# A change to a kernel

A Trainium2 kernel in raw Bass for eight cores. Each change is traced through the code before it is run; then its result is given, and at the end why.

## The reference

~~~python
import jax, jax.numpy as jnp
from jax import lax
import numpy as np
D_MODEL = 1024
BATCH = 4
SEQ = 8192
DEPTH = 1
CHUNK = 64
MIX_WIDTH = D_MODEL
CONV_WIDTH = MIX_WIDTH // 2
CONV_GROUPS = 8
CONV_K = 3
GMLP_WIDTH = MIX_WIDTH - CONV_WIDTH
GMLP_HEADS = 8
GMLP_HEAD_DIM = GMLP_WIDTH // GMLP_HEADS
GMLP_BLOCK = 128
D_FF = 4 * D_MODEL
IN_PROJ = 3 * CONV_WIDTH + 2 * GMLP_WIDTH
EPS = 1e-6
kernel_name = "hybrid_conv_gmlp_parallel_block"
def rmsnorm(x, g):
    xf = x.astype(jnp.float32)
    y = xf * lax.rsqrt(jnp.mean(xf * xf, axis=-1, keepdims=True) + EPS)
    return (y * g.astype(jnp.float32)).astype(x.dtype)
def layernorm(x, g, b):
    xf = x.astype(jnp.float32)
    mu = jnp.mean(xf, axis=-1, keepdims=True)
    xc = xf - mu
    y = xc * lax.rsqrt(jnp.mean(xc * xc, axis=-1, keepdims=True) + EPS)
    return (y * g.astype(jnp.float32) + b.astype(jnp.float32)).astype(x.dtype)
def causal_depthwise_conv(z, w):
    s = z.shape[1]
    zp = jnp.pad(z, ((0, 0), (CONV_K - 1, 0), (0, 0)))
    y = zp[:, 0:s] * w[:, 0]
    for k in range(1, CONV_K):
        y = y + zp[:, k:k + s] * w[:, k]
    return y
def spatial_gating(v, w_s, b_s):
    bsz, s, _ = v.shape
    nb = s // GMLP_BLOCK
    idx = jnp.arange(GMLP_BLOCK)
    mask = (idx[None, :] // CHUNK) <= (idx[:, None] // CHUNK)
    w = jnp.where(mask[None], w_s, jnp.zeros_like(w_s))
    vb = v.reshape(bsz, nb, GMLP_BLOCK, GMLP_HEADS, GMLP_HEAD_DIM)
    out = jnp.einsum('hij,bnjhd->bnihd', w, vb)
    out = out + jnp.transpose(b_s)[None, None, :, :, None]
    return out.reshape(bsz, s, GMLP_WIDTH)
def setup_inputs(seed: int = 0) -> dict:
    key = jax.random.key(seed)
    ks = jax.random.split(key, 16)
    f32 = jnp.float32
    nrm = lambda k, shape, scale: (jax.random.normal(k, shape, f32) * scale)
    return {
        "x": jax.random.normal(ks[0], (BATCH, SEQ, D_MODEL), f32),
        "norm1_g": 1.0 + nrm(ks[1], (DEPTH, D_MODEL), 0.02),
        "w_in": nrm(ks[2], (DEPTH, D_MODEL, IN_PROJ), D_MODEL ** -0.5),
        "conv_w": nrm(ks[3], (DEPTH, CONV_WIDTH, CONV_K), CONV_K ** -0.5),
        "gmlp_ln_g": 1.0 + nrm(ks[4], (DEPTH, GMLP_WIDTH), 0.02),
        "gmlp_ln_b": nrm(ks[5], (DEPTH, GMLP_WIDTH), 0.02),
        "gmlp_ws": nrm(ks[6], (DEPTH, GMLP_HEADS, GMLP_BLOCK, GMLP_BLOCK), GMLP_BLOCK ** -0.5),
        "gmlp_bs": 1.0 + nrm(ks[7], (DEPTH, GMLP_HEADS, GMLP_BLOCK), 0.02),
        "out_norm_conv_g": 1.0 + nrm(ks[8], (DEPTH, CONV_WIDTH), 0.02),
        "out_norm_gmlp_g": 1.0 + nrm(ks[9], (DEPTH, GMLP_WIDTH), 0.02),
        "w_out": nrm(ks[10], (DEPTH, MIX_WIDTH, D_MODEL), MIX_WIDTH ** -0.5),
        "norm2_g": 1.0 + nrm(ks[11], (DEPTH, D_MODEL), 0.02),
        "w_up": nrm(ks[12], (DEPTH, D_MODEL, D_FF), D_MODEL ** -0.5),
        "w_down": nrm(ks[13], (DEPTH, D_FF, D_MODEL), D_FF ** -0.5),
        "final_g": 1.0 + nrm(ks[14], (D_MODEL,), 0.02),
    }
def reference(x, norm1_g, w_in, conv_w, gmlp_ln_g, gmlp_ln_b, gmlp_ws, gmlp_bs,
              out_norm_conv_g, out_norm_gmlp_g, w_out, norm2_g, w_up, w_down, final_g):
    c = CONV_WIDTH
    for l in range(DEPTH):
        h = rmsnorm(x, norm1_g[l])
        p = jnp.einsum('bsd,de->bse', h, w_in[l])
        b_gate = p[..., 0:c]
        c_gate = p[..., c:2 * c]
        xc = p[..., 2 * c:3 * c]
        u = p[..., 3 * c:3 * c + GMLP_WIDTH]
        v = p[..., 3 * c + GMLP_WIDTH:]
        y_a = b_gate * causal_depthwise_conv(c_gate * xc, conv_w[l])
        v = layernorm(v, gmlp_ln_g[l], gmlp_ln_b[l])
        y_b = u * spatial_gating(v, gmlp_ws[l], gmlp_bs[l])
        y = jnp.concatenate([rmsnorm(y_a, out_norm_conv_g[l]),
                             rmsnorm(y_b, out_norm_gmlp_g[l])], axis=-1)
        x = x + jnp.einsum('bse,ed->bsd', y, w_out[l])
        h2 = rmsnorm(x, norm2_g[l])
        a = jax.nn.relu(jnp.einsum('bsd,df->bsf', h2, w_up[l]))
        x = x + jnp.einsum('bsf,fd->bsd', a * a, w_down[l])
    return rmsnorm(x, final_g)
~~~

## The kernel

This version passes the check below. Parts that the changes do not touch are left out, as marked.

~~~python
import contextlib
import random
import numpy as np
import concourse.bass as bass
import concourse.mybir as mybir
from concourse.bass_utils import run_bass_kernel_spmd
F32 = mybir.dt.float32
BF16 = mybir.dt.bfloat16
F16 = mybir.dt.float16
ALU = mybir.AluOpType
AF = mybir.ActivationFunctionType
NCORES = 8
# ... lines 13 to 15 left out
TOK = SEQ * BATCH // NCORES
MT = 512
NMT = TOK // MT
NGRP = NMT // 2
# ... lines 20 to 22 left out
KB = 1024
ENGS = ("pe", "act", "dve", "pool", "sp")
DMA_FIRST, DMA_LAT = 2.3, {"sp": 2.0, "act": 2.0, "pool": 3.5}
class Op:
    __slots__ = ("eng", "fn", "dma_key", "deps", "needs_inc", "sem", "semval", "waits", "idx", "occ", "dur",
# ... lines 28 to 36 left out
    def keys(self):
        return [("ps", id(self))]
# ... lines 39 to 41 left out
    def rearrange(self, *a, **k):
        return Late(self.bank, lambda t: self.fn(t).rearrange(*a, **k))
    def ap(self):
        return self.fn(self.bank.phys)
# ... lines 46 to 48 left out
    def __init__(self, rate=310e3):
        self.rate, self.t, self.work = rate, DMA_FIRST, {"sp": [], "pool": [], "act": []}
# ... lines 51 to 72 left out
class Sched:
# ... lines 74 to 78 left out
    def add(self, eng, fn, reads=(), writes=(), occ=0.1, dur=None, dma_key=None, nbytes=0, key=None, banks=(), margin=0.0,
            packet=1.0, group=None):
        op = Op()
        op.margin, op.packet = margin, packet
        op.eng, op.fn, op.dma_key, op.idx, op.nbytes = eng, fn, dma_key, len(self.ops), nbytes
        op.occ = occ
        op.dur = occ + 0.09 if dur is None else dur
        op.key, op.fixed = op.idx if key is None else key, key is not None
        op.banks = banks
        op.opens = None
        for b in banks:
            if not b.ops:
                op.opens = b
            b.ops.append(op)
            b.left += 1
        op.deps, op.needs_inc, op.sem, op.semval, op.waits = [], False, None, None, []
        deps = {}
        for k in reads:
            for w in self.last_w.get(k, ()):
                deps[id(w)] = w
        for k in writes:
            joins = group is not None and self.groups.get(k, (None, None))[0] == group
            for w in self.groups[k][1] if joins else list(self.last_w.get(k, ())) + self.readers.get(k, []):
                deps[id(w)] = w
        for k in reads:
            self.readers.setdefault(k, []).append(op)
        for k in writes:
            if group is not None and self.groups.get(k, (None, None))[0] == group:
                self.last_w[k].append(op)
                continue
            self.groups[k] = (group, list(self.last_w.get(k, ())) + self.readers.get(k, []))
            self.last_w[k] = [op]
            self.readers[k] = []
        deps.pop(id(op), None)
        op.deps = list(deps.values())
        self.ops.append(op)
        return op
# ... lines 116 to 150 left out
    def replay(self, order, late, lat=0.12):
        t_free = {e: 0.0 for e in ENGS}
        queues, cold, end = Queues(), 3.4, 0.0
        for o in order:
# ... lines 155 to 158 left out
            occ = o.occ
# ... lines 160 to 212 left out
    def place(self, ops, phys, lat=0.12):
# ... lines 214 to 231 left out
        while True:
# ... lines 233 to 261 left out
            occ = op.occ
# ... lines 263 to 286 left out
        keys = []
# ... lines 288 to 307 left out
    def emit(self, eng, e):
        waited = {}
        for op in self.by_eng[eng]:
# ... lines 311 to 321 left out
            if op.dma_key is not None:
# ... lines 323 to 325 left out
class Arena:
    def __init__(self, nc, base):
        self.nc, self.base = nc, base
    def buf(self, name, off, shape, dt):
        esz = 4 if dt == F32 else 2
        n = int(np.prod(shape))
        t = self.nc.alloc_sbuf_tensor_at(name, [128] + list(shape), dt, offset=self.base + off)
        return Buf(t, off, n * esz // shape[0])
# ... lines 334 to 338 left out
    def keys(self, i=0, n=1):
        a = self.off + i * self.stride
        b = self.off + (i + n) * self.stride
        return [("sb", p) for p in range(a // KB, (b + KB - 1) // KB)]
def build_program():
    nc = bass.Bass("TRN2", target_bir_lowering=False)
    S = Sched()
    def din(name, shape):
        return nc.dram_tensor(name, shape, F32, kind="ExternalInput").ap()
    xN = din("xN", [NMT, 4, 128, 1024])
    xT = din("xT", [NMT, 128, 8 * MT])
# ... lines 350 to 352 left out
    bsf_d = din("bsf", [128, 4, 128])
    wst_d = din("wst", [128, 8, 128])
    wv_d = din("wv", [128, 8, 512])
    wcxb_d = din("wcxb", [4, 128, 8 * 3 * 128])
    wu_d = din("wu", [128, 8, 512])
    wo_d = din("wo", [2, 128, 4 * 1024])
    wup_d = din("wup", [16, 128, 2048])
# ... lines 360 to 369 stand in the diff
        ar = Arena(nc, base)
        PS = [es.enter_context(nc.psum_tensor(f"PS{i}", [128, MT], F32)) for i in range(8)]
        PRM = ar.buf("PRM", 0, [NPRM], F32)
        ONESD = ar.buf("ONESD", 256, [128], BF16)
        ONESE = ar.buf("ONESE", 512, [128], BF16)
        ONE1 = ar.buf("ONE1", 768, [64], F16)
        SMALL = ar.buf("SMALL", 1 * KB, [64], F32)
        BIAS = ar.buf("BIAS", 2 * KB, [4, 128], F32)
        WST = ar.buf("WST", 4 * KB, [8, 128], F16)
        EPST = SMALL[:, 0:1]
        LNS, LNR, WMEAN = SMALL[:, 4:8], SMALL[:, 8:12], SMALL[:, 16:24]
        SSX, SS1, SSF = SMALL[:, 36:40], SMALL[:, 40:44], SMALL[:, 48:56]
        o = 6
        WV = ar.buf("WV", o * KB, [8, 512], F16)
        WCXB = [ar.buf(f"WCXB{c}", (o + 8 + 6 * c) * KB, [8, 3, 128], F16) for c in range(4)]
        WU = ar.buf("WU", (o + 32) * KB, [8, 512], F16)
        DUMP = [ar.buf(f"DUMP{i}", (o + 40 + i) * KB, [MT], BF16) for i in range(2)]
        DUMPW = ar.buf("DUMPW", (o + 40) * KB, [2, MT], BF16)
        Z = ar.buf("Z", (o + 42) * KB, [4, 640], F32)
        YA = ar.buf("YA", (o + 52) * KB, [4, MT], F32)
        YB = ar.buf("YB", (o + 60) * KB, [4, MT], F32)
        SQ = [ar.buf(f"SQ{i}", (o + a) * KB, [4, MT], BF16) for i, a in enumerate((78, 68))]
        YN = ar.buf("YN", (o + 68) * KB, [7, 4, MT // 2], F16)
        HT = [ar.buf("HT0", (o + 126) * KB, [8, MT], F16), ar.buf("HT1", (o + 82) * KB, [8, MT], F16)]
# ... lines 394 to 400 stand in the diff
        STC = [ar.buf(f"STC{i}", (o + a) * KB, [4, 3, 128], F32) for i, a in enumerate((134, 142, 182, 166, 174))]
        WO = ar.buf("WO", (o + 166) * KB, [7, 4, MT], F16)
        VH = ar.buf("VH", (o + 194) * KB, [4, MT], F16)
        RU = [ar.buf(f"RU{i}", (o + 8 * i) * KB, [7, 4, 128], F16) for i in range(6)]
        RD = [ar.buf(f"RD{i}", (o + 8 * i) * KB, [8, 512], F16) for i in range(6)]
        A2 = ar.buf("A2", (o + 48) * KB, [8, 7, MT], BF16)
        SN = [ar.buf(f"SN{i}", (o + a) * KB, [3, MT], F32) for i, a in enumerate((104, 142, 182))]
        SN4 = ar.buf("SN4", (o + 110) * KB, [MT], F32)
        DUMPF = ar.buf("DUMPF", (o + 112) * KB, [2, MT], BF16)
        H2 = ar.buf("H2", (o + 114) * KB, [7, 4, MT], F16)
        R = [ar.buf("RA", (o + 150) * KB, [8, MT], F32), ar.buf("RB", (o + 166) * KB, [8, MT], F32)]
        GFR = ar.buf("GFR", (o + 188) * KB, [2, MT], F32)
        assert base + (o + 200) * KB <= nc.sbuf_top
        XH = YB[:, 0, 0:8 * HW].rearrange("p (k j) -> p k j", k=8)
        RSH = YB[:, 1, 0:HW]
        CH = YB[:, 2, 0:4 * HW].rearrange("p (c j) -> p c j", c=4)
        ZH = YB[:, 3, 0:4 * HW].rearrange("p (c j) -> p c j", c=4)
        HQ = [ar.buf("HQ0", (o + 68) * KB, [8, HW], BF16), ar.buf("HQ1", (o + 69) * KB, [8, HW], F16)]
        SQH, HH = HQ[0][:, :, :], HQ[1][:, :, :]
        WSB = [ar.buf(f"WSB{i}", (o + 150 + 2 * i) * KB, [MT], F32) for i in range(3)]
# ... lines 421 to 427 left out
        def nxt(name, n):
            v = rot.get(name, 0)
            rot[name] = (v + 1) % n
            return v
# ... lines 432 to 434 left out
        def pe(bank, mms, reads):
            def fn(e):
                ins = None
                for (o_, l, r, st, sp) in mms:
                    ins = e.matmul(real(o_), lhsT=l, rhs=r, start=st, stop=sp, skip_group_check=True)
                return ins
            occ = sum(max(r.shape[-1], 64) for (_o, _l, r, _s, _p) in mms) / 2370.0
            S.add("pe", fn, reads=reads, writes=bank.keys(), occ=occ, dur=occ + 0.2, banks=[bank])
        def act(out, in_, func, reads, writes, n=MT, **kw):
            aps = sum(1 for v in kw.values() if not isinstance(v, (int, float)))
            S.add("act", lambda e: e.activation(out=out, in_=real(in_), func=func, **kw), reads=reads, writes=writes,
                  occ=(n / 1.2 + 100 + 70 * aps) / 1000, dur=(n / 1.2 + 290 + 70 * aps) / 1000,
                  banks=[in_.bank] if isinstance(in_, Late) else [])
        def dve(fn, reads, writes, n=MT, rate=1, src=None):
            S.add("dve", fn, reads=reads, writes=writes, occ=(n / rate + 90) / 960,
                  dur=(n / rate + 237) / 960, banks=[src.bank] if isinstance(src, Late) else [])
        def tt(out, in0, in1, op, reads, writes, n=MT, rate=1):
            dve(lambda e: e.tensor_tensor(out=out, in0=real(in0), in1=in1, op=op), reads, writes, n, rate, in0)
        def stt(out, in0, scalar, in1, op0, op1, reads, writes, n=MT):
            dve(lambda e: e.scalar_tensor_tensor(out=out, in0=real(in0), scalar=scalar, in1=in1, op0=op0, op1=op1),
                reads, writes, n + 53, 1, in0)
        def scale(ap, col, keys, n):
            dve(lambda e: e.tensor_scalar(out=ap, in0=ap, scalar1=col, scalar2=None, op0=ALU.mult), keys + CONST,
                keys, n, 4)
        def dma(eng, out, in_, reads, writes, dkey, nbytes, key=None, margin=0.5, packet=1.0):
            S.add(eng, lambda e: e.dma_start(out=out, in_=in_), reads=reads, writes=writes, dma_key=dkey,
                  nbytes=nbytes, occ={"sp": 0.6, "act": 0.5, "pool": 1.0}[eng], key=key, margin=margin, packet=packet)
        def rstd(out_ap, bank, n, writes, in_ap=None, reads=None):
            act(out_ap, bank[:, 0:n] if in_ap is None else in_ap, AF.Ln,
                (bank.keys() if reads is None else reads) + ONES, writes, n=n, bias=EPST, scale=1.0)
            act(out_ap, out_ap, AF.Exp, writes, writes, n=n, scale=-0.5)
        def halve(q, n):
            h = n // 2
            tt(q[:, 0:h, :], q[:, 0:h, :], q[:, h:n, :], ALU.add, q.keys(0, n), q.keys(0, h), n=h * MT, rate=2)
        def warm(reads, n):
            bank = bank8()
            pe(bank, [(bank[:, 0:128], ONESD[:, :], ONESD[:, :], True, True)] * n, ONES + reads)
        def stats(src, q, n, ones, rows=2, first=False):
            bank = bank8()
            for j in range(0, n, 2):
                act(q[:, j:j + 2, :], src[:, j:j + 2, :], AF.Square, src.keys(j, 2), q.keys(j, 2), n=2 * MT)
            while n > rows:
                halve(q, n)
                n //= 2
            for i in range(0, n, 2):
                pe(bank, [(bank[:, :], ones[:, :], q[:, j, :], j == 0, j == n - 1) for j in (i, i + 1)],
                   q.keys(i, 2) + ONES)
                if first:
                    warm(q.keys(i, 2), 8 if i + 2 < n else 52)
            return bank
        def first(n=[-1000]):
            n[0] += 1
            return n[0]
        def load_x(m, chain=None):
            b = X[(m + 1) % 3]
            for j in range(4):
                after = [] if chain is None else chain[-3]
                landed = [("landed", "x", m, j)]
                dma("sp" if m < 3 else "pool", rows(b, j), xN[m, j], after, b.keys(2 * j, 2) + landed,
                    ("xl", m < 3, (m + 1) % 3, j),
                    4 * 128 * 2 * MT, key=first() if m < 3 else None, margin=0.5 if m < 2 else 4.0)
                if chain is not None:
                    chain.append(landed)
        def load_first(js):
            for j in js:
                src = xT[0, :, 2 * MT * j:2 * MT * (j + 1)].rearrange("p (k t) -> p k t", k=2)
                dma("sp", X[1][:, 2 * j:2 * j + 2, :], src, [], X[1].keys(2 * j, 2), ("xf", j), 4 * 128 * 2 * MT,
                    key=first())
        def rows(b, s):
            return b[:, 2 * s:2 * s + 2, :].rearrange("p a n -> p (a n)")
        def turn(out, in_, reads, writes, dkey, nbytes, group=None, margin=1.0):
            S.add("sp", lambda e: e.dma_start_transpose(out=out, in_=in_), reads=reads, writes=writes, dma_key=dkey,
                  nbytes=2.6 * nbytes, occ=0.6, margin=margin, packet=0.7, group=group)
        def squares(b, s, dump, acc, key):
            act(dump[:, :, :], b[:, 2 * s:2 * s + 2, :], AF.Square, b.keys(2 * s, 2), dump.keys(0, 2) + [key],
                n=2 * MT + 170, accum_out=acc)
# ... lines 511 to 520 stand in the diff
            for s in range(4):
                squares(b, s, DUMPW, SSX[:, s:s + 1], ("ssx", s))
            keys = [("ssx", s) for s in range(4)]
            rstd_rows(SSX, 4, keys, keys)
        def load_h(m, chain=None):
            h = HT[m % 2]
            for k in range(0, 8, 4):
                landed = [("landed", "h", m, k)]
                dma("pool", h[:, k:k + 4, :], xT[m, :, MT * k:MT * (k + 4)].rearrange("p (k t) -> p k t", k=4),
                    chain[-3] if chain else [], h.keys(k, 4) + landed, ("hl", m % 2, k), 4 * 128 * 4 * MT,
                    key=first() if m == 1 else None, margin=1.0 if m == 1 else 3.0, packet=1.7)
# ... lines 532 to 546 stand in the diff
               out.keys(k0, n), n=n * MT)
        def first_norm(m, bank):
            rs, src = (RS1[0], X[1]) if m == 0 else (RSX, HT[1])
            rstd(rs[:, :], bank, MT, rs.keys())
            for k in range(0, 8, 2):
                normalize(HT[m], src, rs, k, 2)
        def halo():
            act(SQH, XH, AF.Square, YB.keys(0), HQ[0].keys(), n=256)
            bank = bank8()
            pe(bank, [(bank[:, 0:HW], ONESD[:, :], SQH[:, k, :], k == 0, k == 7) for k in range(8)],
               HQ[0].keys() + ONES)
            rstd(RSH, bank, HW, YB.keys(1))
            tt(HH, XH, RSH.unsqueeze(1).broadcast_to([128, 8, HW]), ALU.mult, YB.keys(0, 2), HQ[1].keys(), n=8 * HW)
        def halo_c(c):
            w, bank = WCXB[c], bank8()
            pe(bank, [(bank[:, HW * j:HW * (j + 1)], w[:, k, j, :], HH[:, k, :], k == 0, k == 7)
                      for j in range(2) for k in range(8)], HQ[1].keys() + w.keys(0, 8))
            act(CH[:, c, :], bank[:, 0:HW], AF.Identity, bank.keys(), YB.keys(2), n=HW)
            tt(ZH[:, c, :], bank[:, HW:2 * HW], CH[:, c, :], ALU.mult, bank.keys() + YB.keys(2), YB.keys(3), n=HW)
            dve(lambda e: e.tensor_copy(out=Z[:, c, 126:128], in_=ZH[:, c, HW - 2:HW]), YB.keys(3), Z.keys(c), n=2)
        def stage_v(m):
            h = HT[m % 2]
# ... lines 569 to 578 left out
            act(LNR, LNS, AF.Ln, [("lns", t) for t in range(4)] + CONST, [("lnr",)], n=4, bias=EPST, scale=1.0 / 512.0)
            act(LNR, LNR, AF.Exp, [("lnr",)], [("lnr",)], n=4, scale=-0.5)
            for t in range(4):
                act(VH[:, t, :], banks[t][:, :], AF.Identity, banks[t].keys() + [("lnr",)], VH.keys(t),
                    scale=LNR[:, t:t + 1])
        def stage_conv(m, c):
            h, w = HT[m % 2], WCXB[c]
            bC, bX, bB = bank8(), bank8(), bank8()
            nk = 2 if m < 1 else 4
            for k0 in range(0, 8, nk):
                for j, bank in enumerate((bC, bX, bB)):
                    pe(bank, [(bank[:, :], w[:, k, j, :], h[:, k, :], k == 0, k == 7)
                              for k in range(k0, k0 + nk)], h.keys(k0, nk) + w.keys(k0, nk))
            act(Z[:, c, 128:640], bC[:, :], AF.Identity, bC.keys(), Z.keys(c))
            tt(Z[:, c, 128:640], bX[:, :], Z[:, c, 128:640], ALU.mult, bX.keys() + Z.keys(c), Z.keys(c))
            act(YA[:, c, :], Z[:, c, 128:640], AF.Identity, Z.keys(c) + CONST, YA.keys(c), scale=pcol(CW, 3 * c + 2))
            for i in (1, 0):
                stt(YA[:, c, :], Z[:, c, 126 + i:638 + i], pcol(CW, 3 * c + i), YA[:, c, :], ALU.mult, ALU.add,
                    Z.keys(c) + YA.keys(c) + CONST, YA.keys(c))
            tt(YA[:, c, :], bB[:, :], YA[:, c, :], ALU.mult, bB.keys() + YA.keys(c), YA.keys(c))
            act(Z[:, c, 126:128], Z[:, c, 638:640], AF.Identity, Z.keys(c), Z.keys(c), n=2)
        def stage_su(m, c):
            h = HT[m % 2]
# ... lines 602 to 607 left out
            bias_b = BIAS[:, c, :].unsqueeze(1).broadcast_to([128, 4, 128])
            stt(YB[:, c, :].rearrange("p (t i) -> p t i", t=4), bS[:, :].rearrange("p (t i) -> p t i", t=4),
                pcol(GLN, c), bias_b, ALU.mult, ALU.add, bS.keys() + [("BIAS",)] + CONST, YB.keys(c))
            tt(YB[:, c, :], bU[:, :], YB[:, c, :], ALU.mult, bU.keys() + YB.keys(c), YB.keys(c))
        def y_norm(src, q, quads, rows):
            rs = RS1[SQ.index(q)]
            rstd(rs[:, :], stats(src, q, 4, ONESE, rows), MT, rs.keys())
            for i, quad in enumerate(quads):
                ts = slice(i * MT // 2, (i + 1) * MT // 2)
                tt(YN[:, quad, :, :], src[:, :, ts], rs[:, ts].unsqueeze(1).broadcast_to([128, 4, MT // 2]), ALU.mult,
                   src.keys(0, 4) + rs.keys(), YN.keys(quad), n=2 * MT)
        def out_proj(m):
            x = X[(m + 1) % 3]
            for u in range(2):
                def prod(bank, p, first, last):
                    a, b = p
                    pe(bank, [(bank[:, :], YN[:, b, k, 128 * u:128 * u + 128], WO[:, a, k, :], first and k == 0,
                               last and k == 3) for k in range(4)],
                       YN.keys(b) + WO.keys(a))
                def add(h, d_, bank):
                    j = 2 * (2 * h + u) + d_
                    tt(x[:, j, :], bank[:, :], x[:, j, :], ALU.add, bank.keys() + x.keys(j), x.keys(j))
                winograd(prod, add, 0, 1)
                for h in range(2):
                    s = 2 * h + u
                    squares(x, s, DUMPW if m + 1 < NMT else DUMPF, SS1[:, 2 * u + h:2 * u + h + 1], ("ss1", u, h))
                    dma("sp", x1_d[m, s], rows(x, s), x.keys(2 * s, 2), [("x1", m, s)], ("xs", (m + 1) % 3, s),
# ... lines 635 to 637 left out
                for h in range(2):
                    s = 2 * h + u
                    i, ap, hk = normed_rows(x, s, SS1[:, 2 * u + h:2 * u + h + 1], [("ss1", u, h)])
                    dma("act", h2_d[m, 128 * s:128 * s + 128, :], ap, hk, [("h2d", m, s)], ("hs", i), 2 * 128 * 1024)
        def wsum(p, n):
            tt(p[:, 4, :, :], p[:, 3, :, :], p[:, 2, :, :], ALU.add, p.keys(2, 2), p.keys(4), n=4 * n, rate=2)
            tt(p[:, 3:6:2, :, :], p[:, 0:1, :, :].broadcast_to([128, 2, 4, n]), p[:, 3:5, :, :], ALU.subtract,
               p.keys(0) + p.keys(3, 2), p.keys(3) + p.keys(5), n=8 * n, rate=2)
            tt(p[:, 6, :, :], p[:, 1, :, :], p[:, 5, :, :], ALU.add, p.keys(1) + p.keys(5), p.keys(6), n=4 * n, rate=2)
        def combine(p, dst, src, dkeys, reads, margin):
            i, lkey, skey = dkeys
            dma("pool", p[:, 0:4, :, :], src, reads,
                p.keys(0, 4), lkey, 4 * 128 * 2048, margin=margin, packet=1.7)
# ... lines 651 to 663 stand in the diff
        free = list(range(RG))
        cur = {}
        def load_w(n):
            s, kind = free.pop(0), plan[n]
            if kind[0] == "u":
                b = RU[s]
                dma("sp", b[:, :, :, :], wsu_d[kind[1]].rearrange("p (a k n) -> p a k n", a=7, k=4), [("ws", kind[1])],
# ... lines 671 to 696 stand in the diff
                form(5, 0, 4, ALU.subtract)
                form(3, 0, 3, ALU.subtract)
            else:
                form(6, 1, 5, ALU.add)
            return None
        def tsum(v, kf, n, done=[]):
            tt(v(0, 3, 2), v(1, 3, 1), v(2, 4, 1), ALU.subtract, kf(1) + kf(2) + kf(3), kf(0) + kf(2), n=2 * n, rate=2)
            tt(v(5, 6, 1), v(2, 3, 1), v(1, 2, 1), ALU.subtract, kf(1) + kf(2), kf(5), n=n, rate=2)
            tt(v(6, 7, 1), v(4, 5, 1), v(5, 6, 1), ALU.add, kf(4) + kf(5), kf(6) + done, n=n, rate=2)
        def h2_part(g, h):
            m = 2 * g + h
            for kk in range(2):
                q = ((3, 2), (4, 1))[kk][h]
                turn(H2[:, q, :, :], h2_d[m, :, 512 * kk:512 * kk + 512], [("h2d", m, s) for s in range(4)], h2k(q),
                     ("h2t", q), 2 * 512 * 512, margin=4.0)
                for k in range(4):
                    scale(H2[:, q, k, :], pcol(G2, 4 * kk + k), h2k(q, k), MT)
# ... lines 714 to 719 left out
        def h2k(q, k=None):
            a = H2.off + q * 4 * KB
            return [("sb", p) for p in (range(a // KB, a // KB + 4) if k is None else [a // KB + k])]
        def a2k(q, j):
            return [("sb", (A2.off + (q * 7 + j) * KB) // KB)]
        def load_r(g, s, pace=[]):
            for h in range(2):
                m = 2 * g + h
                dma("pool", rows(R[h], s), x1_d[m, s], [("x1", m, s)] + pace, R[h].keys(2 * s, 2), ("rl", h, s),
                    4 * 128 * 2 * MT, margin=4.0)
        def banks_acd():
            return bank8(), bank8(), bank8()
        def up_unit(q, s):
            bA, bC, bD = banks_acd()
            w = RU[s]
            def prod(bank, p, first, last):
                a, b = p
                pe(bank, [(bank[:, :], w[:, a, k, :], H2[:, b, k, :], first and k == 0, last and k == 3)
                          for k in range(4)], h2k(b) + w.keys(a))
            A, C, Dk = bA.keys(), bC.keys(), bD.keys()
            sn = SN[nxt("sn", 3)]
            def add(i, bank):
                tt(sn[:, i, :], bank[:, :], sn[:, i, :], ALU.add, bank.keys() + sn.keys(i), sn.keys(i))
            def snap(i, bank):
                act(sn[:, i, :], bank[:, :], AF.Identity, bank.keys(), sn.keys(i))
# ... lines 745 to 747 left out
            add(2, bD)
# ... lines 749 to 754 left out
            add(1, bC)
            act(A2[:, q, 3, :], sn[:, 2, :], AF.Square, sn.keys(2), a2k(q, 3))
            prod(bA, P7, False, False)
            add(0, bA)
# ... lines 759 to 761 left out
            stt(A2[:, q, 1:3, :], sn[:, 0:2, :], 0.0, sn[:, 0:2, :], ALU.max, ALU.mult, sn.keys(0, 2),
                a2k(q, 1) + a2k(q, 2), n=2 * MT)
            tsum(lambda i, j, d: A2[:, q, i:j:d, :], lambda j: a2k(q, j), MT, [("up", q)])
        def winograd(prod, add, d1, d2):
            bA, bC, bD = banks_acd()
            prod(bA, P1, True, False)
            add(0, d1, bA)
            prod(bD, P2, True, True)
            add(0, d1, bD)
            prod(bC, P5, True, False)
            add(1, d2, bC)
            prod(bA, P6, False, False)
            add(1, d1, bA)
            prod(bC, P3, False, True)
            add(1, d1, bC)
            prod(bA, P7, False, False)
# ... lines 778 to 784 stand in the diff
            def step(p, w, s):
                a, b = p
                bank = chains[s][p]
                pe(bank, [(bank[:, :], A2[:, q, b, 128 * s:128 * s + 128], w[:, q, :], p in (P1, P2, P5) and q == 0,
                           p in (P2, P3, P4) and q == 7) for q in range(8)],
                   [x for q in range(8) for x in a2k(q, b)] + w.keys(0, 8))
                h, d_ = adds[p]
                b, j = R[h], 2 * s + d_
# ... lines 793 to 805 stand in the diff
                    finish(s)
        def gains(g, s):
            for h in (1, 0):
                squares(R[h], s, DUMPF, SSF[:, 2 * s + h:2 * s + h + 1], ("ssf", s, h))
                rstd_rows(SSF[:, 2 * s + h:2 * s + h + 1], 1, [("ssf", s, h)], [("ssf", s, h)])
        def piece(g, s, after):
            for h in (1, 0):
                b = R[h]
                for d_ in range(2):
                    j = 2 * s + d_
                    stt(b[:, j, :], b[:, j, :], SSF[:, 2 * s + h:2 * s + h + 1], GFR[:, d_, :], ALU.mult, ALU.mult,
                        b.keys(j) + GFR.keys(d_) + [("ssf", s, h)] + after, b.keys(j))
                dma("sp", oN[2 * g + h, s], rows(b, s), b.keys(2 * s, 2), [("out", 2 * g + h, s)], ("os", h, s),
                    4 * 128 * 2 * MT)
        load_first(range(2))
        dma("sp", XH, xh, [], YB.keys(0), ("misc", 4), 128 * KB, key=first())
        dma("sp", PRM[:, :], prm_d, [], [("prm",)], ("misc", 0), 4 * 128 * NPRM, key=first())
        load_first(range(2, 4))
        x0 = X[1]
        gate = [x0.keys(2), x0.keys(4), x0.keys(6)]
        stage = [3, 4, 2, 0, 1]
        def wload(dst, src, name, nbytes):
            landed = [("landed",) + name]
            i = stage.pop(0)
            stage.append(i)
            dma("sp", dst[i], src, gate[-3], STG[i].keys(0, 4) + landed, ("w", i), nbytes, key=first())
            gate.append(landed)
            return i
        def consts(e):
            e.memset(ONESD[:, :], 1.0 / D)
# ... lines 836 to 838 left out
        S.add("dve", consts, writes=[("const0",)], occ=0.6)
# ... lines 840 to 842 left out
        first_norm(0, stats(X[1], XQ[0], 8, ONESD, 8, True))
        def gain(out, in_, col, reads, writes, n):
            dve(lambda e: e.tensor_scalar(out=out, in0=in_, scalar1=col, scalar2=None, op0=ALU.mult),
                reads + CONST, writes, n, 2)
# ... lines 847 to 853 left out
        def load_v(j):
            ks = range(4 * j, 4 * j + 4)
            i = wload([b[:, :, :] for b in STG], wv_d[:, 4 * j:4 * j + 4, :], ("v", j), 1024 * KB)
            for k in ks:
                act(DUMP[k % 2][:, :], STG[i][:, k % 4, :], AF.Identity, STG[i].keys(k % 4),
                    DUMP[k % 2].keys() + [("wm", k)],
                    n=MT + 170, accum_out=WMEAN[:, k:k + 1])
            dve(lambda e: e.tensor_scalar(out=WMEAN[:, 4 * j:4 * j + 4], in0=WMEAN[:, 4 * j:4 * j + 4],
                                          scalar1=-1.0 / 512.0, scalar2=None, op0=ALU.mult),
                [("wm", k) for k in ks], [("wm", k) for k in ks], n=4)
            for k in ks:
                dve(lambda e, k=k: e.tensor_scalar(out=WV[:, k, :], in0=STG[i][:, k % 4, :], scalar1=WMEAN[:, k:k + 1],
                                                   scalar2=pcol(G1, k), op0=ALU.add, op1=ALU.mult),
                    STG[i].keys(k % 4) + [("wm", k)] + CONST, WV.keys(k), n=MT, rate=2)
# ... lines 868 to 873 left out
        after = gate[-3]
        for i, (dst, src) in enumerate(((WSF[0], wst_d[:, 0:4, :]), (WSF[1], wst_d[:, 4:8, :]), (BSF, bsf_d))):
            dma("sp", dst, src, after, WSB[i].keys(), ("misc", i + 1), 256 * KB, key=first())
# ... lines 877 to 880 left out
        load_h(1, gate)
        first_norm(1, stats(HT[1], XQ[1], 8, ONESD, 8))
# ... lines 883 to 887 left out
        def bias():
# ... lines 889 to 895 left out
            tt(BIAS[:, :, :], bank[:, :].rearrange("p (c i) -> p c i", c=4),
               PRM[:, BLN:BLN + 4].unsqueeze(2).broadcast_to([128, 4, 128]), ALU.mult, bank.keys() + CONST, [("BIAS",)])
            tt(BIAS[:, :, :], BIAS[:, :, :], BSF, ALU.add, [("BIAS",)] + WSB[2].keys(), [("BIAS",)])
        def late_loads():
            stage[:] = [0, 1, 2]
            for i, kk, mm in ((0, 0, 0), (1, 1, 0), (2, 1, 1), (3, 0, 1)):
                n = wload([b[:, :, :] for b in STG],
                          wo_d[kk].rearrange("p (k n) -> p k n", k=4)[:, :, MT * mm:MT * (mm + 1)], ("o", i), 1024 * KB)
                for k in range(4):
                    if i < 2:
                        gain(WO[:, i, k, :], STG[n][:, k, :], pcol(GCONV, 4 * kk + k), STG[n].keys(k), [WO.keys(i)[k]], MT)
                    else:
                        act(WO[:, i, k, :], STG[n][:, k, :], AF.Identity, STG[n].keys(k) + CONST, [WO.keys(i)[k]],
                            scale=pcol(GCONV, 4 * kk + k))
            wsum(WO, MT)
            load_x(0, gate)
            load_x(2, gate)
# ... lines 913 to 921 stand in the diff
        def refill(n):
            for _ in range(n):
                if pos["n"] < len(plan):
                    s = load_w(pos["n"])
                    if s is not None:
                        slots.append(s)
                    pos["n"] += 1
        def up(q):
            (s,) = use(1)
# ... lines 931 to 942 stand in the diff
                if m == 0:
                    if c == 1:
                        continue
# ... lines 946 to 952 stand in the diff
            y_norm(YA, SQ[0], (3, 2), 2 if m else 4)
            if last:
# ... lines 955 to 962 stand in the diff
            if m == 0:
                late_loads()
            if m + 2 < NMT:
                x_stats(m + 2)
            y_norm(YB, SQ[1], (4, 1), 2 if m else 4)
            tsum(lambda i, j, d: YN[:, i:j:d, :, :], lambda j: YN.keys(j), 2 * MT)
            if last:
                refill(2)
                up(0)
                up(1)
            else:
                stage_v(m + 1)
# ... lines 975 to 983 stand in the diff
                stage_conv(m + 1, 0)
            if m + 3 < NMT:
                load_x(m + 3)
        dma("pool", GFR[:, :, :].rearrange("p a n -> p (a n)"), gfr_d, [], GFR.keys(0, 2), ("gf",), 4 * 128 * 1024)
        done = None
        for g in range(NGRP):
            for p in range(2):
                for q in range(2 if g == 0 and p == 0 else 0, 8):
                    up(q)
                    if p == 0 and q % 2:
                        if done is not None:
                            piece(g - 1, q // 2, [("up", (1, 3, 5, 7)[q // 2])])
                        if g > 0:
                            load_r(g, q // 2)
                        else:
                            for s_ in ((0, 1), (2,), (3,))[q // 2 - 1]:
                                load_r(g, s_, [("up", q - 2)])
                if p == 1 and g + 1 < NGRP:
                    h2_stage(g + 1)
# ... lines 1003 to 1009 stand in the diff
                    gains(g, s)
        S.schedule(PS)
        dma_keys = S.resolve()
        eng_sems = {e_: es.enter_context(nc.semaphore(f"sem_{e_}")) for e_ in ENGS}
        dma_sems = {k: es.enter_context(nc.semaphore("dma_" + "_".join(str(x) for x in k))) for k in dma_keys}
        S.assign(eng_sems, dma_sems)
        block = es.enter_context(nc.Block())
        @block.tensor
        def _(e):
            S.emit("pe", e)
        @block.scalar
        def _(e):
            S.emit("act", e)
        @block.vector
        def _(e):
            S.emit("dve", e)
        @block.gpsimd
        def _(e):
            S.emit("pool", e)
        @block.sync
        def _(e):
            S.emit("sp", e)
            for k in dma_sems:
                if k[0] == "os":
                    e.wait_ge(dma_sems[k], S.final_dma[k])
    return nc
_CACHE = {}
def _host_inputs(inp):
# ... lines 1038 to 1076 left out
    for c in range(NCORES):
        b, half = c // 2, c % 2
# ... lines 1079 to 1089 left out
def kernel(**inputs):
# ... lines 1091 to 1096 left out
    for c in range(NCORES):
        b, half = c // 2, c % 2
        out[b, half * TOK:(half + 1) * TOK, :] = np.asarray(res.results[c]["oN"]).reshape(TOK, D)
    return out
~~~

## The check

Each version is built for the chip and then run in the instruction-level simulator with its race detector on. The run must end, and the outputs must be finite and agree with the reference within bounds. A version can fail by a data race, a semaphore race, a deadlock, NaN or inf, wrong values, a read of memory that it has not written, or a refusal by the build. The simulator fills memory that was never written with NaN and refuses most reads of bytes that still belong to an earlier tile.

## Change 1, to the kernel above

~~~diff
--- before.py
+++ after.py
@@ -360,10 +360,9 @@
     wdn_d = din("wdn", [2, 4, 128, 4096])
     oN = nc.dram_tensor("oN", [NMT, 4, 128, 1024], F32, kind="ExternalOutput").ap()
     x1_d = nc.dram_tensor("x1_s", [NMT, 4, 128, 1024], F32, kind="Internal").ap()
-    rs_d = nc.dram_tensor("rs_s", [NMT, 1, MT], F32, kind="Internal").ap()
     h2_d = nc.dram_tensor("h2_s", [NMT, MT, 1024], F16, kind="Internal").ap()
     wsu_d = nc.dram_tensor("wsu_s", [16, 128, 3584], F16, kind="Internal").ap()
-    wsd_d = nc.dram_tensor("wsd_s", [2, 7, 128, 8, 512], F16, kind="Internal").ap()
+    wsd_d = nc.dram_tensor("wsd_s", [2, 4, 128, 8, 512], F16, kind="Internal").ap()
     es = contextlib.ExitStack()
     with es:
         base = (nc.sbuf_base + 1023) // 1024 * 1024
@@ -394,7 +393,7 @@
         XQ = [ar.buf(f"XQ{i}", (o + a) * KB, [8, MT], BF16) for i, a in enumerate((126, 90))]
         PREP = [ar.buf(f"PREP{i}", (o + a) * KB, [7, 4, 128], F16) for i, a in enumerate((90, 97))]
         RS1 = [ar.buf(f"RS1{i}", (o + a) * KB, [MT], F32) for i, a in enumerate((78, 68))]
-        HTK = [ar.buf(f"HTK{i}", (o + a) * KB, [2, MT], F16) for i, a in enumerate((106, 108, 198))]
+        HTK = [ar.buf(f"HTK{i}", (o + a) * KB, [2, MT], F16) for i, a in enumerate((104, 106, 108, 198))]
         RSX = ar.buf("RSX", (o + 104) * KB, [MT], F32)
         X = [ar.buf(f"X{i}", (o + a) * KB, [8, MT], F32) for i, a in enumerate((134, 110, 150))]
         STG = [ar.buf(f"STG{i}", (o + a) * KB, [4, MT], F32) for i, a in enumerate((134, 142, 182, 166, 174))]
@@ -511,10 +510,15 @@
         def rstd_rows(ap, n, reads, writes):
             act(ap, ap, AF.Ln, reads + ONES, writes, n=n, bias=EPST, scale=1.0 / D)
             act(ap, ap, AF.Exp, writes, writes, n=n, scale=-0.5)
-        def normed_rows(b, s, col, reads):
-            i = nxt("hth", 3)
-            act(HTK[i][:, :, :], b[:, 2 * s:2 * s + 2, :], AF.Identity, b.keys(2 * s, 2) + reads,
-                HTK[i].keys(0, 2), n=2 * MT, scale=col)
+        def normed_rows(b, s, col, reads, x=False):
+            i = nxt("htx", 2) if x else 2 + nxt("hth", 2)
+            if x:
+                dve(lambda e: e.tensor_scalar(out=HTK[i][:, :, :], in0=b[:, 2 * s:2 * s + 2, :], scalar1=col,
+                                              scalar2=None, op0=ALU.mult),
+                    b.keys(2 * s, 2) + reads, HTK[i].keys(0, 2), n=2 * MT, rate=2)
+            else:
+                act(HTK[i][:, :, :], b[:, 2 * s:2 * s + 2, :], AF.Identity, b.keys(2 * s, 2) + reads,
+                    HTK[i].keys(0, 2), n=2 * MT, scale=col)
             return i, HTK[i][:, :, :].rearrange("p a n -> p (a n)"), HTK[i].keys(0, 2)
         def x_stats(m):
             b = X[(m + 1) % 3]
@@ -532,15 +536,10 @@
                 if chain is not None:
                     chain.append(landed)
         def x_norm(m):
-            h = HT[m % 2]
-            S.add("sp", lambda e: e.dma_start(out=rs_d[m, 0, :].rearrange("(s p) -> p s", s=4), in_=SSX,
-                                              allow_slow_non_contiguous=True),
-                  reads=[("ssx", s) for s in range(4)], writes=[("rsd", m)], dma_key=("rss",), nbytes=64 * KB, occ=0.6,
-                  margin=1.0)
-            dma("sp", RSX[:, :], rs_d[m].broadcast_to([128, MT]), [("rsd", m)], RSX.keys(), ("rsl",), 256 * KB,
-                margin=1.0)
-            for k in range(0, 8, 2):
-                normalize(h, h, RSX, k, 2)
+            b, h = X[(m + 1) % 3], HT[m % 2]
+            for s in range(4):
+                i, ap, keys = normed_rows(b, s, SSX[:, s:s + 1], [("ssx", s)], True)
+                turn(h[:, :, 128 * s:128 * s + 128], ap, keys, h.keys(0, 8), ("xt", i), 2 * 128 * 1024, group=("ht", m))
         def normalize(out, src, rs, k0, n):
             tt(out[:, k0:k0 + n, :], src[:, k0:k0 + n, :],
                rs[:, :].unsqueeze(1).broadcast_to([128, n, MT]), ALU.mult, src.keys(k0, n) + rs.keys(),
@@ -651,13 +650,13 @@
             wsum(p, 128)
             dma("sp", dst, p[:, :, :, :], p.keys(0, 7), [("ws", i)], skey, 2 * 128 * 3584, packet=1.4)
         def prep(i, n):
-            if i < 16:
-                dst = wsu_d[i].rearrange("p (a k n) -> p a k n", a=7, k=4)
-                src = wup_d[i].rearrange("p (a k n) -> p a k n", a=4, k=4)
-            else:
-                dst = wsd_d[0, :, :, i - 16, :].rearrange("a p (k n) -> p a k n", k=4)
-                src = wdn_d[0, :, :, 512 * (i - 16):512 * (i - 15)].rearrange("a p (k n) -> p a k n", k=4)
-            combine(PREP[n], dst, src, (i, ("pl", n), ("ps", n)), WO.keys(3) if i < 2 else [], 5.0)
+            combine(PREP[n], wsu_d[i].rearrange("p (a k n) -> p a k n", a=7, k=4),
+                    wup_d[i].rearrange("p (a k n) -> p a k n", a=4, k=4), (i, ("pl", n), ("ps", n)),
+                    WO.keys(3) if i < 2 else [], 5.0)
+        def half(i, pace):
+            p, a, h = i // 8, (0, 1, 3, 2)[i // 2 % 4], i % 2
+            dma("pool", wsd_d[p, a, 64 * h:64 * h + 64].rearrange("p q n -> p (q n)"), wdn_d[p, a, 64 * h:64 * h + 64],
+                pace, [("wd", p, a, h)], ("wh", i % 4), 4 * 64 * 4096, margin=5.0, packet=1.7)
         P1, P2, P3, P4, P5, P6, P7 = (0, 3), (1, 4), (6, 1), (2, 6), (4, 2), (5, 5), (3, 0)
         RG = len(RU)
         ORDER = (P1, P2, P5, P6, P3, P7, P4)
@@ -671,26 +670,15 @@
                     b.keys(0, 7), ("wl", s), 2 * 128 * 3584, margin=3.0, packet=1.4)
                 return s
             b, (_, p, a) = RD[s], kind
-            if kind[0] == "d":
-                dma("sp", b[:, :, :], wsd_d[p, a], [("wd", 1, a)] if p else [("ws", 16 + q) for q in range(8)], b.keys(0, 8), ("wl", s), 2 * 128 * 4096, margin=3.0,
-                    packet=1.4)
-                return s
             cur[a] = s
             def form(i, x, y, op):
                 d, x, y = RD[cur[i]], RD[cur[x]], RD[cur[y]]
                 for q in (0, 4):
                     tt(d[:, q:q + 4, :], x[:, q:q + 4, :], y[:, q:q + 4, :], op, x.keys(q, 4) + y.keys(q, 4),
                        d.keys(q, 4), n=4 * MT, rate=2)
-                keep(i)
-            def keep(i):
-                d = RD[cur[i]]
-                dma("sp", wsd_d[p, i], d[:, :, :], d.keys(0, 8), [("wd", p, i)], ("wk", cur[i]), 2 * 128 * 4096,
-                    packet=1.4)
-            if kind[0] == "r":
-                dma("pool", b[:, :, :], wdn_d[p, a].rearrange("p (q n) -> p q n", q=8), [], b.keys(0, 8), ("wr", s),
-                    4 * 128 * 4096, margin=5.0, packet=1.7)
-                if a != 3:
-                    keep(a)
+            if kind[0] == "d":
+                dma("sp", b[:, :, :], wsd_d[p, a], [("wd", p, a, h) for h in range(2)], b.keys(0, 8), ("wl", s),
+                    2 * 128 * 4096, margin=3.0, packet=1.4)
             elif a == 4:
                 form(4, 3, 2, ALU.add)
             elif a == 5:
@@ -778,7 +766,7 @@
             add(1, d2, bA)
             prod(bA, P4, False, True)
             add(0, d2, bA)
-        def down(raw, finish):
+        def down(finish):
             chains = [{P1: bA, P6: bA, P7: bA, P4: bA, P2: bD, P5: bC, P3: bC}
                       for bA, bC, bD in (banks_acd() for _ in range(4))]
             adds = {P1: (0, 0), P2: (0, 0), P5: (1, 1), P6: (1, 0), P3: (1, 0), P7: (1, 1), P4: (0, 1)}
@@ -793,13 +781,13 @@
                 tt(b[:, j, :], bank[:, :], b[:, j, :], ALU.add, bank.keys() + b.keys(j), b.keys(j))
             together = 7 if finish is None else 3
             for p in ORDER[:together]:
-                n = cur[p[0]] if raw else use(1)[0]
+                n = cur[p[0]]
                 for s in range(4):
                     step(p, RD[n], s)
                 free.append(n)
                 refill(1)
             if finish is not None:
-                ws = [RD[i] for i in use(4)]
+                ws = [RD[cur[p[0]]] for p in ORDER[3:]]
                 for s in range(4):
                     for p, w in zip(ORDER[3:], ws):
                         step(p, w, s)
@@ -913,9 +901,8 @@
             load_x(1, gate)
         slots = []
         plan = [i for g in range(NGRP) for p in range(2) for i in
-                [("u", 8 * p + q) for q in range(8)] +
-                ([("d", p, q[0]) for q in ORDER] if (g, p) != (0, 1) else
-                 [("r", p, a) for a in (0, 1, 3, 2)] + [("s", p, a) for a in (4, 5, 6)])]
+                [("u", 8 * p + q) for q in range(8)] + [("d", p, a) for a in (0, 1, 3, 2)] +
+                [("s", p, a) for a in (4, 5, 6)]]
         pos = {"n": 0}
         def use(n):
             return [slots.pop(0) for _ in range(n)]
@@ -931,12 +918,17 @@
             up_unit(q, s)
             free.append(s)
             refill(1)
+        def half_some(m):
+            for i in range(2):
+                if m >= 1 and pos["half"] < 16:
+                    half(pos["half"], [("landed", "x", min(m + 2, NMT - 1), 3)])
+                    pos["half"] += 1
         def prep_some(m):
-            if m >= 1 and pos["prep"] < 24:
+            if m >= 2 and pos["prep"] < 16:
                 n = pos["prep"]
                 prep(n, n % 2)
                 pos["prep"] += 1
-        pos["prep"] = 0
+        pos["prep"] = pos["half"] = 0
         for m in range(NMT):
             last = m + 1 == NMT
             for c in range(1, 4):
@@ -946,7 +938,7 @@
                     halo_c(c)
                     if c == 2:
                         bias()
-                if m != 1 or c >= 2:
+                if m != 1 or c >= 3:
                     stage_conv(m, c)
                 if c == 1:
                     prep_some(m)
@@ -955,8 +947,10 @@
                 refill(4)
             for c in range(4):
                 stage_su(m, c)
-                if c in (0, 2) or c == 1 and m < 4:
+                if c in (0, 2):
                     prep_some(m)
+                if c == 3:
+                    half_some(m)
             if last:
                 h2_part(0, 1)
                 h2_sums()
@@ -975,9 +969,8 @@
             if m == NMT - 2:
                 h2_part(0, 0)
             if m + 2 < NMT:
-                load_h(m + 2)
                 x_norm(m + 2)
-            for c in range(2 if m == 0 else 0):
+            for c in range(3 if m == 0 else 0):
                 stage_conv(m + 1, c)
             out_proj(m)
             if not last and m > 0:
@@ -1003,7 +996,7 @@
                 def finish(s):
                     gains(NGRP - 1, s)
                     piece(NGRP - 1, s, [])
-                down(g == 0 and p == 1, finish if g == NGRP - 1 and p == 1 else None)
+                down(finish if g == NGRP - 1 and p == 1 else None)
             done = g
             if g < NGRP - 1:
                 for s in range(4):
~~~

### Trace

1. Hunks in order.
 - DRAM: `rs_d` goes. `wsd_d` shrinks from `[2, 7, ...]` to `[2, 4, 128, 8, 512]`.
 - `HTK` grows to four 2 KiB buffers at o+104, 106, 108 and 198.
 - `normed_rows` gains `x`: `HTK[0..1]` through the vector engine, `HTK[2..3]` through the scalar engine.
 - `x_norm` becomes four `normed_rows` plus `turn` from SBUF into `HT[m % 2]`, keys `("xt", i)`, group `("ht", m)`.
 - `prep` handles only i < 16. New `half` copies half of a `wdn_d` matrix to `wsd_d` with a cast, on pool, semaphores `("wh", i % 4)`.
 - `load_w` loses kinds "r" and `keep`. "d" now sets `cur` and returns None.
 - `down` uses `cur` for all slots, and `plan` has four "d" and three "s" per pass.
 - Counts change for `prep_some`, for `half_some` and for the early `stage_conv(1, c)`.

2. Is `HTK` placed over something untracked? `HTK[0]` covers o+104..106, which is `RSX`. `RSX` serves `first_norm(1, ...)`, and its key is the first of the same KiB numbers. `PREP[1]` ends at 97+7 = 104, `X[1]` starts at 110, and `VH` ends at 198. `SN[0]` covers 104..110 and is also keyed by KiB. `HTK[0]` therefore shares a key with `RSX` and with `SN[0]`, and these overlaps make a dependency.

3. Is the new vector instruction legal? `tensor_scalar` reads fp32 SBUF `[128, 2, 512]`, a `[128,1]` fp32 scalar from `SSX`, and writes F16 in SBUF. No PSUM is touched, and the operand shapes agree. `i`, `b`, `s` and `col` are locals of the call, so the lambda keeps the proper values.

4. Does `x_norm` see the right x? At m = 0, `load_x(2)` in `late_loads` fills `X[0]`, then `x_stats(2)` writes `SSX`, then `x_norm(2)` reads `X[(2+1)%3]` = `X[0]`. At m = 1, `load_x(3)` was recorded after `out_proj(0)`. At m = 5, `x_norm(7)` reads `X[2]`, loaded at m = 4. Each read precedes `out_proj` of that tile, which overwrites x. The scale is per token 128s+p, as in the old `"(s p) -> p s"`.

5. Do the transposes order correctly? For s = 0..3 the input is `[128, 1024]` F16 and the output `h[:, :, 128*s:128*s+128]`, 256-byte aligned. That gives h[p, k, t] = x[t, 128k+p]. The group lets the four skip each other because their columns are disjoint. `self.groups[k][1]` still gives each the older readers, and `last_w` keeps all four for later matmuls. `("xt", 0)` is used at s = 0 and s = 2, but the second rewrite of `HTK[0]` waits for the first transpose to finish reading. All transposes are issued from sp, so the Trainium skill's DMA page warning about two transposing streams (silent corruption of both) does not apply. It also requires 2-byte data, an SBUF destination and partitions in multiples of 16, which hold.

6. Do the early conv stages cover each c once? At m = 0 `range(3)` gives `stage_conv(1, 0..2)`. At m = 1 the loop skips c < 3 and runs c = 3. For m > 0, `stage_conv(m + 1, 0)` runs after `out_proj`. Every c of tile 1 runs once.

7. Does the six-slot ring hold the new plan? Before the first pass, `refill(4)` and `refill(2)` hold u0..u5. `up(0)` and `up(1)` bring u6 and u7, `up(2..5)` bring d0, d1, d3, d2, `up(6)` forms 4 and `up(7)` forms 5 and rewrites 3. The slots now hold 0, 1, 3, 2, 4, 5. In `down`, P1 uses matrix 0 and frees its slot, and the refill forms 6 from 1 and 5. P2 then uses 1, P5 uses 4, P6 uses 5, P3 uses 6, P7 uses 3 and P4 uses 2. The other six refills load the next u0..u5. In the last pass three steps run first, and `cur` then supplies 5, 6, 3, 2. Only "u" loads enter `slots`, which matches `use(1)` in `up`. No slot starves.

8. Are all 16 "u" preps made? `prep_some` runs at c == 1 in the conv loop and at c in (0, 2) in the su loop, for m >= 2. That is three per tile over m = 2..7, 18 chances for 16. The count closes.

9. Are all 16 halves made? `TOK` = 8192·4/8 = 4096, so `NMT` = 8. `half_some(m)` is called once per m, at c == 3. Inside, `for i in range(2)` with `if m >= 1 and pos["half"] < 16` issues two. m = 1 gives halves 0, 1; m = 4 gives 6, 7; m = 7 gives 12, 13. The total is 7·2 = 14. `half` and `half_some` are new names, so any other call would be in the diff, and there is none.

10. What are halves 14 and 15? `p = 14 // 8` = 1 and `a = (0, 1, 3, 2)[14 // 2 % 4]` = index 3, which is 2; h = 0 and 1. So all of `wsd_d[1, 2]` stays unwritten. The old writers, `keep` and the 24-count `prep`, are gone.

11. Who reads it? `plan` contains `("d", 1, 2)` for each g. `load_w` does `dma("sp", b[:, :, :], wsd_d[p, a], [("wd", p, a, h) ...])`. `last_w.get(k, ())` for `("wd", 1, 2, h)` is empty, so nothing refuses or waits and the load proceeds. `RD[cur[2]]` then holds the NaN fill. `form(4, 3, 2, ALU.add)` spreads it to 4, then to 5 and 6. P5, P6, P3 and P4 multiply with it, and `tt(b[:, j, :], bank...)` adds it into `R`, which `piece` stores to `oN`. The failure occurs on every schedule.

12. Is `("wh", i % 4)` sound? Half 0 (m = 1) and half 4 (m = 3) share a semaphore. Their DRAM ranges differ, and the pace key waits only for an x load, so no printed data dependency orders half 4 behind half 0's completion. The Trainium skill's DMA page warns that two DMAs in flight on one semaphore can satisfy the first one's wait early. Whether `resolve` chains DMAs of one key stands in left-out lines, so this stays possible, not shown.

13. Weighing: the missing halves 14 and 15 are certain and reach every token's output through the second down pass. The shared `("wh", ...)` semaphore is a possible earlier report as a semaphore race. A report of the unwritten DRAM read itself is another form of the same fault, but the load is a plain copy of NaN fill. The forecast is NaN in the down weights and in the output.

Verdict before the run: it produces NaN or inf (chance of passing: 4 in 100).

### Result

The version produced NaN or inf.

~~~text
NonfiniteError: wsd_s has 524288 nan elements, 100%
~~~

## Trying a fix

Steps 9 to 11 found it. The message's 524288 is 128·8·512, one whole `wsd_d[p, a]`, and 100% fits both halves of `wsd_d[1, 2]` missing. It names the scratch tensor, so the load itself was refused. `half_some` must supply 16 calls; `range(3)` does, with the pace kept.

~~~diff
--- before.py
+++ after.py
@@ -920,5 +920,5 @@
             refill(1)
         def half_some(m):
-            for i in range(2):
+            for i in range(3):
                 if m >= 1 and pos["half"] < 16:
                     half(pos["half"], [("landed", "x", min(m + 2, NMT - 1), 3)])
~~~

Tiles 1 to 5 now issue three halves each, 15 in all, and tile 6 issues the last; the bound of 16 stops there. Every half is recorded before the first "d" load, so each load gets its dependency. No buffer or semaphore is added, and one tile never uses a `("wh", i % 4)` twice. The remaining risk is that sharing across tiles, which likely rests on `resolve`, or a value fault that the NaN hid. Chance of passing: 77 in 100.

The patched version passed the check.

The pass confirms that the two missing halves were the fault; the patched version was not run on a chip. The patch cures it: all of `wsd_d` is now written before its loads. It gives up the spread of two halves per tile. Letting the guard admit `m` = 0 would also give 16 (not run), but the two halves issued there would have nothing to pace them, since `load_x(2, gate)` is recorded later, in `late_loads`. The forecast's `resolve` rests on left-out lines; the run raised nothing there.

## Why change 1 failed

The deciding rule is in the check: a version may not read memory that it has not written. A key without a writer gives a load nothing to wait for. Before the change, `keep` saved the second pass's matrices to `wsd_d` as they were loaded or formed, before any later group read them. A chip would be harmed too (not run): the second down pass would use whatever the DRAM held as weights.

The trace in hindsight. The forecast of NaN was right: step 9 decided it by counting, and step 10 named the unwritten slice. Step 11 is false where it says that nothing refuses the load and that the load proceeds: the run stopped at `wsd_s`, so the spread to the output was not observed; step 13 allowed for that form. Step 12 rested on left-out lines of `resolve`. The patched version keeps `("wh", i % 4)` and passed, so the simulator raised nothing there; what orders those DMAs is still not shown.

To carry over. When a change moves the filling of a scratch tensor into calls spread over a loop, multiply calls per trip by the trips the guard admits and compare with the pieces the readers need; an upper-bound guard such as `pos["half"] < 16` does not make the count reach 16.
